# A change to a kernel

A Trainium2 kernel in raw Bass. Each change is traced through the code before it is run; then its result is given, and at the end why.

## The inputs

From the reference program:

~~~python
D_MODEL = 1024
BATCH = 1
SEQ = 512
DEPTH = 2
A_HEADS = 16
A_KV_HEADS = 4
A_HEAD_DIM = 64
A_REP = A_HEADS // A_KV_HEADS
IDX_HEADS = 8
IDX_DIM = 64
IDX_TOPK_MAX = 256
Q_BLOCK = 128
A_Q = A_HEADS * A_HEAD_DIM
A_KV = A_KV_HEADS * A_HEAD_DIM
A_IN = A_Q + 2 * A_KV + IDX_HEADS * IDX_DIM + IDX_DIM + IDX_HEADS
A_SPLITS = (A_Q, A_Q + A_KV, A_Q + 2 * A_KV, A_Q + 2 * A_KV + IDX_HEADS * IDX_DIM,
            A_Q + 2 * A_KV + IDX_HEADS * IDX_DIM + IDX_DIM)
B_HEADS = 4
B_DK = D_MODEL // 2 // B_HEADS
B_DV = D_MODEL // B_HEADS
B_GATE_RANK = 16
B_GATE_TAU = 16.0
B_CHUNK = 64
B_QK = B_HEADS * B_DK
B_V = B_HEADS * B_DV
B_IN = 2 * B_QK + 2 * B_V + B_GATE_RANK
B_SPLITS = (B_QK, 2 * B_QK, 2 * B_QK + B_V, 2 * B_QK + 2 * B_V)
D_FF = 4 * D_MODEL
ROPE_THETA = 500000.0
ROT_DIM = A_HEAD_DIM // 4
LN_EPS = 1e-5
RMS_EPS = 1e-6
DN_ALPHA = (2 * DEPTH) ** 0.25
DN_BETA = (8 * DEPTH) ** -0.25
N_A_LAYERS = (DEPTH + 1) // 2
N_B_LAYERS = DEPTH // 2
DEPTH_2 = 1
def setup_inputs(seed=0):
    out = dict(first_inputs(seed))
    for name, value in second_inputs(seed + 1).items():
        if name != "x":
            out[name + "_2"] = value
    return out
def setup_inputs(seed=0):
    import zlib
    import numpy as np
    out = dict(_drawn_inputs(seed))
    spreads = {}
    factors = {'b_b_a': 5.668,
     'b_g_norm': 8.0,
     'norm_mix_g_2': 8.0,
     'q_norm_g_2': 8.0,
     'k_norm_g_2': 8.0,
     'conv_b_2': 200.0,
     'mlstm_norm_g_2': 31.79,
     'norm_ffn_g_2': 11.503,
     'final_norm_g_2': 22.954}
    for name, (base, spread) in spreads.items():
        noise = np.random.default_rng([zlib.crc32(name.encode()), seed]).standard_normal(out[name].shape)
        drawn = base * np.exp(spread * noise) if base else spread * noise
        out[name] = jnp.asarray(drawn.astype(out[name].dtype))
    for name, factor in factors.items():
        out[name] = (out[name] * factor).astype(out[name].dtype)
    return out
~~~

## The kernel

This version passes the check below. Parts that the changes do not touch are left out, as marked.

~~~python
from contextlib import ExitStack
import numpy as np
import concourse.bass as bass
from concourse import mybir
F = mybir.dt.float32
R = mybir.dt.float32r
I32 = mybir.dt.int32
U8 = mybir.dt.uint8
ALU = mybir.AluOpType
ACT = mybir.ActivationFunctionType
AX = mybir.AxisListType.X
P = 128
T = 4
SEQ = 512
D = 1024
ALPHA = 4.0 ** 0.25
BIG = 1e30
NRAW = 3
NHL = 2
CH = 2048
LEVELS = [64, 32, 16, 8, 4, 2, 1]
C_ID, C_CB, C_CBT, C_ONE, C_INV, C_RC, C_RS = 0, 128, 256, 384, 512, 520, 776
C_END = 1032
# ... lines 24 to 33 left out
        tok = t * P + i
# ... lines 35 to 44 left out
class Line:
    def __init__(self, sem):
        self.sem, self.n, self.todo, self.seen = sem, 0, [], {}
    def put(self, after, fn, mark=True):
        for tok in after:
            if tok is None:
                continue
            sem, v = tok
            if self.seen.get(sem.name, 0) < v:
                self.seen[sem.name] = v
                self.todo.append(lambda e, s=sem, v=v: e.wait_ge(s, v))
        if not mark:
            self.todo.append(fn)
            return None
        self.n += 1
        self.todo.append(lambda e: fn(e).then_inc(self.sem, 1))
        return (self.sem, self.n)
    def last(self):
        return (self.sem, self.n)
def program(nc, x, positions, a_w_in, a_w_o, b_w_in, b_w_a2, b_b_a, b_g_norm, b_w_o, ln_mix_g, ln_mix_b,
# ... lines 65 to 68 left out
    with ctx:
        def sb(name, shape, dt=F):
            return ctx.enter_context(nc.sbuf_tensor(name, shape, dt))
        def sem(name):
            return ctx.enter_context(nc.semaphore(name))
# ... lines 74 to 76 left out
        raw = sb("raw", [P, NRAW, CH])
# ... lines 78 to 81 left out
        C = sb("C", [P, C_END])
        LM = sb("LM", [P, 8 * P], U8)
        gb = sb("gb", [P, 2048])
        A = sb("A", [P, 13344])
        small = sb("small", [P, 576])
# ... lines 87 to 92 left out
        bank = [ctx.enter_context(nc.psum_tensor(f"bank{i}", [P, 512], F)) for i in range(8)]
        PE, DVE, ACTE, POOL, SP = (Line(sem(n)) for n in ("s_pe", "s_dve", "s_act", "s_pool", "s_sp"))
        s_raw = [sem(f"s_raw{i}") for i in range(NRAW)]
        s_in = sem("s_in")
        s_gb = sem("s_gb")
        s_acc = sem("s_acc")
# ... lines 99 to 101 left out
        ones = C[:, C_ONE:C_ONE + P]
        CB = C[:, C_CB:C_CB + P]
        CBT = C[:, C_CBT:C_CBT + P]
        dumps = [0]
        def dump(name, ap, after):
            if dbg is None or name not in dbg:
                return
            dst = dbg[name]
            SP.put(after, lambda e: e.dma_start(dst, ap).then_inc(s_dbg, 16), mark=False)
            dumps[0] += 1
            SP.todo.append(lambda e, v=16 * dumps[0]: e.wait_ge(s_dbg, v))
        bfree = [None] * 8
        bnext = [0]
        held = set()
        def take(hold=False):
            while bnext[0] in held:
                bnext[0] = (bnext[0] + 1) % 8
            b = bnext[0]
            bnext[0] = (b + 1) % 8
            if hold:
                held.add(b)
            return b
        def v(fn, after=()):
            return DVE.put(after, fn)
        def a(fn, after=()):
            return ACTE.put(after, fn)
        def g(fn, after=()):
            return POOL.put(after, fn)
        def mm(out_, l, r, start, stop, after=(), mark=False):
            return PE.put(after, lambda e: e.matmul(out_, l, r, start=start, stop=stop), mark)
        def mm_group(out_, pairs, after=(), mark=True):
            tok = None
            for i, (l, r) in enumerate(pairs):
                tok = mm(out_, l, r, i == 0, i == len(pairs) - 1, after if i == 0 else (), mark and i == len(pairs) - 1)
            return tok
        def tr(out_, in_, idn, after=(), mark=False):
            return PE.put(after, lambda e: e.transpose(out_, in_, idn), mark)
        n_in = [0]
        def load(dst, src):
            n_in[0] += 1
            SP.put((), lambda e: e.dma_start(dst, src).then_inc(s_in, 16), mark=False)
        def col(n, w):
            return small[:, n:n + w]
        load(posi[:, :], posn)
        load(C[:, :], cst)
        for t in range(T):
            load(h[:, t, :], x[0, t * P:(t + 1) * P, :])
        load(A[:, 12288:13312], lmask)
        load(col(0, 80), cols[:, 0:80])
        load(col(256, 64), cols[:, 80:144])
        BA, CC, GM, GF, CVB = col(0, 4), col(8, 8), col(16, 8), col(24, 8), col(72, 8)
        CW = col(32, 40).rearrange("p (w k) -> p w k", k=8)
        GB = col(80, 16)
        load(GB, gate_b_2[0].partition_broadcast(P))
        SH1, SC1, SH2, SC2 = col(96, 8), col(104, 8), col(112, 8), col(120, 8)
        GC1, GC2 = col(240, 8), col(248, 8)
        LNC = {(n, i): col(256 + 16 * j + 8 * i, 8) for j, n in enumerate(("mg", "mb", "fg", "fb")) for i in range(2)}
        CS1, CS2 = col(128, 8), col(136, 8)
        S0 = (s_in, 16 * n_in[0])
        v(lambda e: e.tensor_copy(LM[:, :], A[:, 12288:13312]), [S0])
        chunks = []
        def plan(w, r0, nk, c0, nc_):
            chunks.append((w[r0:r0 + nk * P, c0:c0 + nc_].rearrange("(k p) n -> p k n", p=P), nk, nc_))
        def plan_tok(w, c0, n):
            if n <= 256:
                plan(w, 0, 8, c0, n)
            else:
                plan(w, 0, 4, c0, n)
                plan(w, 512, 4, c0, n)
        wa, wb, w2 = a_w_in[0], b_w_in[0], w_in_2[0]
        def plan_ada(n):
            plan(w_ada_2[0], (n % 8) * P, 1, (n // 8) * 2048, 2048)
        def plan_mlp(i):
            for n in range(9):
                if n < 8:
                    for q in range(2):
                        plan(mlp_w_up[i], 0, 8, n * 512 + q * 256, 256)
                        if i == 1:
                            plan_ada(3 * n + q)
                if i == 1 and n < 8:
                    plan_ada(3 * n + 2)
                if n > 0:
                    for c in range(2):
                        plan(mlp_w_down[i], (n - 1) * 512, 4, c * 512, 512)
        plan_tok(wa, 1536, 512)
        plan_tok(wa, 2048, 72)
        plan_tok(wa, 1024, 512)
# ... lines 189 to 206 left out
        plan_tok(w2, 2816, 16)
        core2 = [len(chunks)]
        plan_tok(w2, 2304, 512)
        plan_tok(w_out_2[0], 0, 512)
        plan_tok(w_out_2[0], 512, 512)
        FG = [(0, 4), (4, 4), (8, 4), (12, 4), (16, 4), (20, 2)]
        for n in range(len(FG) + 1):
            if n < len(FG):
                f0, nf = FG[n]
                for q in range(nf // 2):
                    plan(w_gate_2[0], 0, 8, (f0 + 2 * q) * P, 256)
                    plan(w_up_2[0], 0, 8, (f0 + 2 * q) * P, 256)
            if n > 0:
                f0, nf = FG[n - 1]
                for c in range(2):
                    plan(w_down_2[0], f0 * P, nf, c * 512, 512)
        used = [0]
        prepped = [0]
        loaded = [0]
        raw_free = [None] * NRAW
        hl_free = [None] * NHL
        ready = {}
        is_ada = set()
        pos = 0
        for n, (src, nk, ncol) in enumerate(chunks):
            if nk == 1:
                is_ada.add(n)
        waiting = []
        limit = [core2[0]]
        def fetch(i):
            if i >= len(chunks):
                return
            if i >= limit[0]:
                waiting.append(i)
                return
            src, nk, ncol = chunks[i]
            s = i % NRAW
            dst = raw[:, s, 0:nk * ncol].rearrange("p (k n) -> p k n", k=nk)
            SP.put([raw_free[s]], lambda e: e.dma_start(dst, src).then_inc(s_raw[s], 16), mark=False)
        def release(after):
            limit[0] = len(chunks)
            for s in range(NRAW):
                raw_free[s] = None
            SP.put(after, lambda e: None, mark=False)
            for i in list(waiting):
                fetch(i)
        def landed(i):
            return (s_raw[i % NRAW], 16 * (i // NRAW + 1))
        slot_of = {}
        nsplit = [0]
        def split_chunk(i):
            if i >= len(chunks) or i in is_ada:
                return
            src, nk, ncol = chunks[i]
            r, n = i % NRAW, nk * ncol
            s = nsplit[0] % NHL
            nsplit[0] += 1
            slot_of[i] = s
            t1 = a(lambda e: e.activation(wh[:, s, 0:n], raw[:, r, 0:n], ACT.Copy), [landed(i), hl_free[s]])
            t2 = v(lambda e: e.tensor_tensor(wl[:, s, 0:n], raw[:, r, 0:n], wh[:, s, 0:n].bitcast(F), ALU.subtract),
                   [landed(i), t1])
            raw_free[r] = t2
            ready[i] = t2
            fetch(i + NRAW)
        def next_chunk():
            i = used[0]
            used[0] += 1
            ahead = i + 1
            while ahead in is_ada:
                ahead += 1
            while prepped[0] <= ahead and prepped[0] < len(chunks):
                if prepped[0] < limit[0]:
                    split_chunk(prepped[0])
                elif prepped[0] == i or limit[0] == len(chunks):
                    raise AssertionError
                else:
                    break
                prepped[0] += 1
            src, nk, ncol = chunks[i]
            s = slot_of[i]
            H = wh[:, s, 0:nk * ncol].rearrange("p (k n) -> p k n", k=nk)
            L = wl[:, s, 0:nk * ncol].rearrange("p (k n) -> p k n", k=nk)
            return H, L, ready[i], s, nk, ncol
        def next_ada():
            i = used[0]
            used[0] += 1
            assert i in is_ada
            return i
        for i in range(NRAW):
            fetch(i)
        background = []
        def tick(n=1):
            for _ in range(n):
                for job in list(background):
                    if next(job, background) is background:
                        background.remove(job)
        def drain():
            while background:
                tick()
        def as_list(r):
            return r if isinstance(r, list) else [r] * 8
        def gemm_tok(n, hi, lo, ready_x, evac, ticks=0):
            bs = [take(True) for _ in range(T)]
            k0 = 0
            rx = as_list(ready_x)
            while k0 < 8:
                H, L, rw, s, nk, ncol = next_chunk()
                assert ncol == n, (ncol, n)
                for t in range(T):
                    for k in range(nk):
                        kk = k0 + k
                        X, Y = hi[:, kk, t * P:(t + 1) * P], lo[:, kk, t * P:(t + 1) * P]
                        o = bank[bs[t]][:, 0:n]
                        first, end = kk == 0, kk == 7
                        mm(o, X, H[:, k, :], first, False, [rw, rx[kk], bfree[bs[t]]] if first else [rw, rx[kk]])
                        mm(o, X, L[:, k, :], False, False)
                        tok = mm(o, Y, H[:, k, :], False, end, mark=(k == nk - 1))
                    if end:
                        bfree[bs[t]] = evac(t, bank[bs[t]][:, 0:n], tok)
# ... lines 326 to 329 left out
        def gemm_T(hi, lo, ready_x, evac, ticks=0):
            H, L, rw, s, nk, ncol = next_chunk()
            assert nk == 8
            rx = as_list(ready_x)
            for j in range(max(1, ncol // P)):
                w = min(P, ncol)
                b = take()
                o = bank[b][0:w, :]
                for k in range(8):
                    c = slice(j * P, j * P + w)
                    mm(o, H[:, k, c], hi[:, k, :], k == 0, False, [rw, rx[k], bfree[b]] if k == 0 else [rx[k]])
                    mm(o, L[:, k, c], hi[:, k, :], False, False)
                    tok = mm(o, H[:, k, c], lo[:, k, :], False, k == 7, mark=(k == 7))
                if (j + 1) * P >= ncol:
                    hl_free[s] = PE.last()
                bfree[b] = evac(j, o, tok)
                tick(ticks)
        def split(src, dh, dl, after):
            t1 = a(lambda e: e.activation(dh, src, ACT.Copy), after)
            return v(lambda e: e.tensor_tensor(dl, src, dh.bitcast(F), ALU.subtract), [t1])
        mid = [A[:, 12288:12800], A[:, 12800:13312]]
        def to_T(src, toks, scale=None, shift=None):
            out_ = []
            mf = [None, None]
# ... lines 354 to 370 left out
            return out_
        def rsqrt(dst, src, n, scale, eps, after, c0=0):
            vv, yy, aa = rsv[:, c0:c0 + n], rsy[:, c0:c0 + n], rsa[:, c0:c0 + n]
            t1 = v(lambda e: e.tensor_scalar(vv, src, scale, eps, ALU.mult, ALU.add), after)
            t2 = a(lambda e: e.activation(yy, vv, ACT.Ln), [t1])
            t3 = a(lambda e: e.activation(yy, yy, ACT.Exp, scale=-0.5), [t2])
            t4 = v(lambda e: e.tensor_tensor(aa, yy, yy, ALU.mult), [t3])
            t5 = v(lambda e: e.tensor_tensor(aa, aa, vv, ALU.mult), [t4])
            t6 = v(lambda e: e.tensor_scalar(aa, aa, -0.5, 1.5, ALU.mult, ALU.add), [t5])
            return v(lambda e: e.tensor_tensor(dst, yy, aa, ALU.mult), [t6])
        ngb = [0]
        def load_gb(dst, src, after):
            ngb[0] += 1
            POOL.put(after, lambda e: e.dma_start(dst, src).then_inc(s_gb, 16), mark=False)
            return (s_gb, 16 * ngb[0])
        ln_rs = small[:, 144:148]
        def ln_stats(t, q, tok):
            return v(lambda e: e.bn_stats(stats[:, t, q, :], h[:, t, q * 512:(q + 1) * 512]), [tok])
        def ln_rows(t, tok):
            ts = v(lambda e: e.bn_aggr(mv[:, t, :], stats[:, t, :, :].rearrange("p a b -> p (a b)")), [tok])
            k = rsqrt(ln_rs[:, t:t + 1], mv[:, t, 1:2], 1, 1.0, 1e-5, [ts], 32 + t)
            return v(lambda e: e.tensor_scalar(h[:, t, :], h[:, t, :], mv[:, t, 0:1], ln_rs[:, t:t + 1],
                                               ALU.subtract, ALU.mult), [k])
        def ln_load(gd, bd):
            free = [POOL.last()]
            load_gb(gb[:, 0:D], gd.partition_broadcast(P), free + [DVE.last(), ACTE.last(), PE.last()])
            return load_gb(gb[:, D:2 * D], bd.partition_broadcast(P), ())
        def ln_finish(nt, tg, gain, shift):
            xr_ = to_T(h, nt, gain, shift)
            read = PE.last()
            toks = []
            for t in range(T):
                k = g(lambda e, t=t: e.tensor_tensor(h[:, t, :], h[:, t, :], gb[:, 0:D], ALU.mult), [tg, read, nt[t]])
                toks.append(g(lambda e, t=t: e.tensor_tensor(h[:, t, :], h[:, t, :], gb[:, D:2 * D], ALU.add), [k]))
            return xr_, toks
        def residual_out(hi_ready, ht):
            toks = [None] * T
            for c in range(2):
                def evac(t, ps, tok, c=c):
                    hv = h[:, t, c * 512:(c + 1) * 512]
                    k = v(lambda e: e.scalar_tensor_tensor(hv, hv, ALPHA, ps, ALU.mult, ALU.add), [tok, ht[t]])
                    toks[t] = ln_stats(t, c, k)
                    if c:
                        toks[t] = ln_rows(t, toks[t])
                    return k
                gemm_tok(512, xh, xl, hi_ready, evac)
            return toks
        u_free = [None, None]
        def down(n, nf, u_ready, evac):
            bsel = n % 2
            for c in range(2):
                H, L, rw, s, nk, ncol = next_chunk()
                assert nk == nf
                for t in range(T):
                    b = take()
                    for f in range(nf):
                        X = uh[:, bsel, f, t * P:(t + 1) * P]
                        Y = ul[:, bsel, f, t * P:(t + 1) * P]
                        mm(bank[b][:, :], X, H[:, f, :], f == 0, False, [rw, u_ready, bfree[b]] if f == 0 else ())
                        mm(bank[b][:, :], X, L[:, f, :], False, False)
                        tok = mm(bank[b][:, :], Y, H[:, f, :], False, f == nf - 1, mark=(f == nf - 1))
                    bfree[b] = evac(n, t, c, bank[b][:, :], tok)
                hl_free[s] = PE.last()
            u_free[bsel] = PE.last()
        def mlp(x_ready, ht, between=lambda n: None, finish=None):
            toks = [None] * T
            urdy = {}
            rb = A[:, 0:2048].rearrange("p (n s) -> p n s", n=4)
            prev = [None] * 4
            def evac_down(n, t, c, ps, tok):
                hv = h[:, t, c * 512:(c + 1) * 512]
                if n == 0:
                    toks[t] = v(lambda e: e.scalar_tensor_tensor(hv, hv, ALPHA, ps, ALU.mult, ALU.add), [tok, ht[t]])
                else:
                    toks[t] = v(lambda e: e.tensor_tensor(hv, hv, ps, ALU.add), [tok, toks[t]])
                k = toks[t]
                if n == 7:
                    toks[t] = ln_stats(t, c, k)
                    if c:
                        toks[t] = (finish or ln_rows)(t, toks[t])
                return k
            for n in range(9):
                if n < 8:
                    for q in range(2):
                        def evac(j, ps, tok, q=q, n=n):
                            i = 2 * q + j
                            r = rb[:, i, :]
                            t1 = a(lambda e: e.activation(r, ps, ACT.Relu), [tok, prev[i]])
                            t2 = v(lambda e: e.tensor_tensor(r, r, r, ALU.mult), [t1])
                            prev[i] = urdy[n] = split(r, uh[:, n % 2, i, :], ul[:, n % 2, i, :], [t2, u_free[n % 2]])
                            return t1
                        gemm_T(xh, xl, x_ready, evac)
                        between(3 * n + q)
                    between(3 * n + 2)
                if n > 0:
                    down(n - 1, 4, urdy[n - 1], evac_down)
            return toks
        pf = small[:, 148:152]
        ang = small[:, 152:184]
        nn = small[:, 184:216]
        rot = sb("rot", [P, 2, T, 16])
        cosd, sind = rot[:, 0, :, :], rot[:, 1, :, :]
        t0 = v(lambda e: e.tensor_copy(pf, posi[:, :]), [S0])
        a3 = ang.rearrange("p (t k) -> p t k", t=T)
        n3 = nn.rearrange("p (t k) -> p t k", t=T)
        t0 = v(lambda e: e.tensor_tensor(a3, pf.unsqueeze(2).broadcast_to([P, T, 8]),
                                         C[:, C_INV:C_INV + 8].unsqueeze(1).broadcast_to([P, T, 8]), ALU.mult), [t0])
        MAGIC = 12582912.0
# ... lines 479 to 486 left out
        t1 = a(lambda e: e.activation(sind[:, :, 8:16], a3, ACT.Sin), [t0])
        t2 = a(lambda e: e.activation(n3, a3, ACT.Sin, scale=0.5), [t0, t1])
        t3 = v(lambda e: e.tensor_tensor(nn, nn, nn, ALU.mult), [t2])
        t3 = v(lambda e: e.tensor_scalar(cosd[:, :, 0:8], n3, -2.0, 1.0, ALU.mult, ALU.add), [t3])
        t3 = v(lambda e: e.tensor_scalar(cosd[:, :, 8:16], n3, -2.0, 1.0, ALU.mult, ALU.add), [t3])
        rot_ready = v(lambda e: e.tensor_scalar(sind[:, :, 0:8], sind[:, :, 8:16], -1.0, None, ALU.mult), [t1])
        def rotary(view, nh, after):
            ta = gb[:, 0:nh * 16 * T].rearrange("p (t g k) -> p t g k", t=T, k=16)
            tb = gb[:, 512:512 + nh * 16 * T].rearrange("p (t g k) -> p t g k", t=T, k=16)
            cv = cosd.unsqueeze(2).broadcast_to([P, T, nh, 16])
            sv = sind.unsqueeze(2).broadcast_to([P, T, nh, 16])
            x1 = v(lambda e: e.tensor_tensor(ta, view[:, :, :, 0:16], cv, ALU.mult), after)
            x2 = v(lambda e: e.tensor_tensor(tb[:, :, :, 0:8], view[:, :, :, 8:16], sv[:, :, :, 0:8], ALU.mult), after)
            x3 = v(lambda e: e.tensor_tensor(tb[:, :, :, 8:16], view[:, :, :, 0:8], sv[:, :, :, 8:16], ALU.mult), after)
            return v(lambda e: e.tensor_tensor(view[:, :, :, 0:16], ta, tb, ALU.add), [x1, x2, x3])
        def turn(view, nt, dst, after, scale=None):
            last = []
            for j in range(nt):
                b = take()
                for t in range(T):
                    tok = tr(bank[b][:, t * P:(t + 1) * P], view[:, t, j * P:(j + 1) * P], ident,
                             [bfree[b]] + list(after), mark=(t == T - 1))
                d = dst[:, j, :]
                bfree[b] = a(lambda e, b=b, d=d: e.activation(d, bank[b][:, :], ACT.Copy), [tok])
                last.append(bfree[b])
            return last[-1]
        xr = to_T(h, [S0] * T)
# ... lines 514 to 523 left out
        def ev_tmp(t, ps, tok):
            k = a(lambda e: e.activation(tmp[:, t, :], ps, ACT.Copy), [tok])
            ev.append(k)
            return k
# ... lines 528 to 531 left out
        def ev_ik(t, ps, tok):
            for q in range(2):
                a(lambda e, q=q: e.activation(kd1[:, t, q * 64:(q + 1) * 64], ps[:, 0:64], ACT.Copy), [tok])
            k = a(lambda e: e.activation(iw[:, t, :], ps[:, 64:72], ACT.Copy, scale=8.0 ** -0.5))
            ev.append(k)
            return k
# ... lines 538 to 592 left out
        def ev_kv(t, ps, tok):
            kv_ = kd[:, t, :].rearrange("p (g q k) -> p g q k", g=4, q=2)
            pk = ps[:, 0:256].rearrange("p (g k) -> p g k", g=4)
            for q in range(2):
                a(lambda e, q=q: e.activation(kv_[:, :, q, :], pk, ACT.Copy), [tok, scored])
            k = a(lambda e: e.activation(vt[:, t, :], ps[:, 256:512], ACT.Copy))
            ev.append(k)
            return k
# ... lines 601 to 605 left out
            def ev_q(t, ps, tok):
                k = a(lambda e: e.activation(tmp[:, t, :], ps, ACT.Copy), [tok])
                ev.append(k)
                return k
# ... lines 610 to 616 left out
        def attend(bufs, PTs, qv, kv_, vv_, nheads, grp, causal, ready_, emit_o):
            nmx, sm, rc = (att[:, q, 0:nheads, :] for q in range(3))
            N = nheads * T
            NB = len(bufs)
# ... lines 621 to 643 left out
            def norm_(i):
                hd, t = i // T, i % T
                n = P * (t + 1) if causal else SEQ
                pb = bufs[i % NB][:, 0:n]
                k = v(lambda e: e.reciprocal(rc[:, hd, t:t + 1], sm[:, hd, t:t + 1]), [st[i]["e"]])
                st[i]["n"] = v(lambda e: e.tensor_scalar(pb, pb, rc[:, hd, t:t + 1], None, ALU.mult), [k])
# ... lines 650 to 667 left out
            def out_(hd):
                half = slice(64 * (hd % 2), 64 * (hd % 2) + 64)
                PT = PTs[hd % len(PTs)]
# ... lines 671 to 693 left out
        def emit_a(j, ps, tok):
            k = split(ps, xh[:, j, :], xl[:, j, :], [tok])
            oo.append(k)
            return k
# ... lines 698 to 703 left out
        nt = residual_out(oo, [S0] * T)
        xr, ht = ln_finish(nt, tg, LNC["mg", 0], LNC["mb", 0])
        tg = ln_load(ln_mlp_g[0], ln_mlp_b[0])
        nt = mlp(xr, ht)
        xr, ht = ln_finish(nt, tg, LNC["fg", 0], LNC["fb", 0])
# ... lines 709 to 715 left out
        ST = gb[:, 1024:2048].rearrange("p (h n) -> p h n", h=4)
# ... lines 717 to 722 left out
        def ev_al(j, ps, tok):
            al.append(a(lambda e: e.activation(alow, ps, ACT.Copy), [tok]))
            return al[-1]
# ... lines 726 to 733 left out
        t1 = a(lambda e: e.activation(z2, zz, ACT.Abs), [zt])
        t1 = a(lambda e: e.activation(z2, z2, ACT.Exp, scale=-1.0), [t1])
        t1 = v(lambda e: e.tensor_scalar(z2, z2, 1.0, None, ALU.add), [t1])
        t1 = a(lambda e: e.activation(z2, z2, ACT.Ln), [t1])
        t1 = v(lambda e: e.scalar_tensor_tensor(zz, zz, 0.0, z2, ALU.min, ALU.subtract), [t1])
# ... lines 739 to 744 left out
            def ev_qk(j, ps, tok, n=n):
                i = 2 * n + j
                dst = gq[:, i, :] if i < 4 else gk_[:, i - 4, :]
                sc = 128.0 ** -0.5 if i < 4 else 1.0
                qk_r.append(a(lambda e: e.activation(dst, ps, ACT.Copy, scale=sc), [tok]))
                return qk_r[-1]
# ... lines 751 to 756 left out
        def levels():
# ... lines 758 to 760 left out
            def blk(x4, s):
                return x4.rearrange("p h (n two s) -> p h n two s", two=2, s=s)
# ... lines 763 to 775 left out
            def mul_(i):
                c, n = units[i]
                if n == 7:
                    return
                s = LEVELS[n]
                cs = slice(c * P, (c + 1) * P)
                w_, q4, k4 = blk(wb[i % 4], s), blk(gq[:, :, cs], s), blk(gk_[:, :, cs], s)
                v(lambda e: e.tensor_tensor(w_[:, :, :, 1, :], w_[:, :, :, 1, :], q4[:, :, :, 1, :], ALU.mult),
                  [st[i]["e"], qk_done])
                st[i]["m"] = v(lambda e: e.tensor_tensor(w_[:, :, :, 0, :], w_[:, :, :, 0, :], k4[:, :, :, 0, :],
                                                         ALU.mult), [st[i]["e"], qk_done])
            def pe_(i):
                c, n = units[i]
                cs = slice(c * P, (c + 1) * P)
                b = take(True)
                for q in range(4):
                    l, r = (gk_[:, q, cs], gq[:, q, cs]) if n == 7 else (wb[i % 4][:, q, :], wb[i % 4][:, q, :])
                    tok = mm(bank[b][:, q * P:(q + 1) * P], l, r, True, True,
                             [bfree[b], qk_done if n == 7 else st[i]["m"]], q == 3)
                wfree[i % 4] = tok
                st[i]["p"], st[i]["b"] = tok, b
            def put_(i):
                c, n = units[i]
                b = st[i]["b"]
                AT = ATs[c]
                if n == 0:
                    at[c] = v(lambda e: e.memset(AT, 0.0), gb_free + [al[0], ta2, PE.last()])
                mk = LM[:, n * P:(n + 1) * P].unsqueeze(1).broadcast_to([P, 4, P])
                pv = bank[b][:, :].rearrange("p (h s) -> p h s", h=4)
                at[c] = bfree[b] = v(lambda e: e.copy_predicated(AT, mk, pv), [st[i]["p"], at[c]])
                held.discard(b)
            N = len(units)
# ... lines 808 to 819 left out
            def ev_v(t, ps, tok, n=n):
                vr = a(lambda e: e.activation(gv[:, t, n * 512:(n + 1) * 512], ps, ACT.Copy), [tok, b_ready])
                qk_r.append(vr)
                return vr
# ... lines 824 to 830 left out
        def decays(c):
            cs = slice(c * P, (c + 1) * P)
            QE, KD = wb[c % 2], wb[2 + c % 2]
# ... lines 834 to 847 left out
        for c in range(4):
            if c < 3:
                decays(c + 1)
            QE, KD, AT = wb[c % 2], wb[2 + c % 2], ATs[c]
# ... lines 852 to 887 left out
            o_done.append(k2)
        rs = small[:, 216:232]
        rr = rsqrt(rs, ssq[:, :, :].rearrange("p t h -> p (t h)"), 16, 1.0 / 256, 1e-6, [o_done[-1]])
        gnb = gb[:, 0:256]
        tg = load_gb(gnb, b_g_norm[0].partition_broadcast(P), [PE.last(), DVE.last(), ACTE.last()])
        yt = [None] * T
        for t in range(T):
# ... lines 895 to 899 left out
        sgf = [None, None]
        sg_free = [PE.last(), DVE.last()]
        ns = [0]
        def gate_with(dst, ps, tok, after, silu):
            i = ns[0] % 2
            ns[0] += 1
            e_ = sg[i]
            k1 = a(lambda e: e.activation(e_, ps, ACT.Silu if silu else ACT.Sigmoid), [tok, sgf[i]] + sg_free)
            k5 = v(lambda e: e.tensor_tensor(dst, dst, e_, ALU.mult), [k1, after])
            sgf[i] = k5
            return k1, k5
        for n in range(2):
            def ev_r(t, ps, tok, n=n):
                k1, yt[t] = gate_with(gv[:, t, n * 512:(n + 1) * 512], ps, tok, yt[t], True)
                return k1
            gemm_tok(512, xh, xl, xr, ev_r)
        xr = to_T(gv, yt)
        tg = ln_load(ln_mix_g[1], ln_mix_b[1])
        nt = residual_out(xr, ht)
        xr, ht = ln_finish(nt, tg, LNC["mg", 1], LNC["mb", 1])
        cond = small[:, 232:240]
        t1 = a(lambda e: e.activation(cond, CC, ACT.Exp, scale=-1.0), [S0])
        t1 = v(lambda e: e.tensor_scalar(cond, cond, 1.0, None, ALU.add), [t1])
        t1 = v(lambda e: e.reciprocal(cond, cond), [t1])
        cond_ready = v(lambda e: e.tensor_tensor(cond, cond, CC, ALU.mult), [t1])
        acc = A[:, 4096:6144]
        s_k = [None]
        acc_free = [None]
        mod_cols = [SH1, SC1, GC1, SH2, SC2, GC2]
        def ada(n):
            r, kt = n // 8, n % 8
            if kt == 0:
                k = v(lambda e: e.memset(acc, 0.0), [acc_free[0], PE.last() if r == 0 else None])
                POOL.put([k], lambda e: e.dma_start(acc[0:1, :], b_ada_2[0:1, r * 2048:(r + 1) * 2048]).then_inc(s_acc, 16),
                         mark=False)
                s_k[0] = (s_acc, 16 * (r + 1))
            i = next_ada()
            rw = raw[:, i % NRAW, :]
            k = v(lambda e: e.scalar_tensor_tensor(acc, rw, cond[:, kt:kt + 1], acc, ALU.mult, ALU.add),
                  [landed(i), s_k[0], cond_ready])
            s_k[0] = raw_free[i % NRAW] = k
            fetch(i + NRAW)
            if kt == 7:
                b = take()
                for j in range(16):
                    tok = mm(bank[b][:, j:j + 1], acc[:, j * P:(j + 1) * P], ones[:, 0:1], True, True, [bfree[b], k], j == 15)
                acc_free[0] = tok
                for q in range(2):
                    dst = mod_cols[2 * r + q]
                    bfree[b] = v(lambda e, dst=dst, q=q: e.tensor_copy(dst, bank[b][:, 8 * q:8 * q + 8]), [tok])
        def rms_row(t, dst, tok, junk):
            k = a(lambda e: e.activation(junk, h[:, t, :], ACT.Square, accum_out=ssq[:, t, 0:1]), [tok, ACTE.last()])
            k = rsqrt(ln_rs[:, t:t + 1], ssq[:, t, 0:1], 1, 1.0 / D, 1e-6, [k], 32 + t)
            return v(lambda e: e.tensor_scalar(dst[:, t, :], h[:, t, :], ln_rs[:, t:t + 1], None, ALU.mult), [k])
        xn = A[:, 6144:10240].rearrange("p (t n) -> p t n", t=T)
        tg = ln_load(ln_mlp_g[1], ln_mlp_b[1])
        def finish3(t, tok):
            ts = v(lambda e: e.bn_aggr(mv[:, t, :], stats[:, t, :, :].rearrange("p a b -> p (a b)")), [tok])
            k = v(lambda e: e.scalar_tensor_tensor(h[:, t, :], h[:, t, :], mv[:, t, 0:1], gb[:, 0:D], ALU.subtract,
                                                   ALU.mult), [ts, tg])
            k1 = rsqrt(ln_rs[:, t:t + 1], mv[:, t, 1:2], 1, 1.0, 1e-5, [ts], 32 + t)
            ht2[t] = v(lambda e: e.scalar_tensor_tensor(h[:, t, :], h[:, t, :], ln_rs[:, t:t + 1], gb[:, D:2 * D],
                                                        ALU.mult, ALU.add), [k, k1])
            return rms_row(t, xn, ht2[t], A[:, 10240:11264])
        ht2 = [None] * T
        nt = mlp(xr, ht, ada, finish3)
        ht = ht2
        md = DVE.last()
        t1 = v(lambda e: e.tensor_scalar(CS1, SC1, 1.0, None, ALU.add), [md])
        cs1 = v(lambda e: e.tensor_tensor(CS1, CS1, GM, ALU.mult), [t1])
        t1 = v(lambda e: e.tensor_scalar(CS2, SC2, 1.0, None, ALU.add), [md])
        cs2 = v(lambda e: e.tensor_tensor(CS2, CS2, GF, ALU.mult), [t1])
        xr = to_T(xn, [cs1] * T, CS1, SH1)
        ym = A[:, 0:2048].rearrange("p (t n) -> p t n", t=T)
        qT2 = A[:, 2048:4096].rearrange("p (j s) -> p j s", j=4)
        kT2 = A[:, 4096:5120].rearrange("p (j s) -> p j s", j=2)
        v2 = A[:, 5120:5632].rearrange("p (t n) -> p t n", t=T)
        mqk = A[:, 5632:9728].rearrange("p (j s) -> p j s", j=8)
        vx = A[:, 9728:11808].rearrange("p (t h n) -> p t h n", t=T, h=4)
        tm = A[:, 9728:11776].rearrange("p (t n) -> p t n", t=T)
        tm2 = A[:, 0:2048].rearrange("p (t n) -> p t n", t=T)
        kd2 = A[:, 11808:12832].rearrange("p (t n) -> p t n", t=T)
        gqn, gkn = col(320, 64), col(384, 64)
        load_gb(gqn, q_norm_g_2[0].partition_broadcast(P), ())
        tgq = load_gb(gkn, k_norm_g_2[0].partition_broadcast(P), ())
        s32 = sb("s32", [P, 32])
        def norm_rope(x4, w4, nh, gain, after, done):
            k = v(lambda e: e.tensor_tensor(w4.rearrange("p t g k -> p (t g k)"), x4.rearrange("p t g k -> p (t g k)"),
                                            x4.rearrange("p t g k -> p (t g k)"), ALU.mult), after)
            k = v(lambda e: e.tensor_reduce(s32[:, 0:T * nh].rearrange("p (t g) -> p t g", t=T), w4, AX, ALU.add), [k])
            yield
            k = rsqrt(s32[:, 0:T * nh], s32[:, 0:T * nh], T * nh, 1.0 / 64, 1e-6, [k])
            yield
            rsb = s32[:, 0:T * nh].rearrange("p (t g) -> p t g", t=T).unsqueeze(3).broadcast_to([P, T, nh, 64])
            k = v(lambda e: e.tensor_tensor(x4, x4, rsb, ALU.mult), [k])
            yield
            gn = gain.unsqueeze(1).broadcast_to([P, T * nh, 64])
            x3 = x4.rearrange("p t g k -> p (t g) k")
            k = v(lambda e: e.tensor_tensor(x3, x3, gn, ALU.mult), [k, tgq])
            for t in range(T):
                yield
                rcv = C[:, C_RC + t * 64:C_RC + t * 64 + 64].unsqueeze(1).broadcast_to([P, nh, 64])
                rsv_ = C[:, C_RS + t * 64:C_RS + t * 64 + 64].rearrange("p (r a k) -> p r a k", r=2, a=2)
                xv = x4[:, t].rearrange("p g (r a k) -> p g r a k", r=2, a=2)
                wv = w4[:, t].rearrange("p g (r a k) -> p g r a k", r=2, a=2)
                for q in range(2):
                    sv = rsv_[:, :, q, :].unsqueeze(1).broadcast_to([P, nh, 2, 16])
                    k1 = v(lambda e, wv=wv, xv=xv, sv=sv, q=q: e.tensor_tensor(wv[:, :, :, q, :], xv[:, :, :, 1 - q, :], sv,
                                                                             ALU.mult), [k])
                k2 = v(lambda e, t=t, rcv=rcv: e.tensor_tensor(x4[:, t], x4[:, t], rcv, ALU.mult), [k1])
                k3 = v(lambda e, t=t: e.tensor_tensor(x4[:, t], x4[:, t], w4[:, t], ALU.add), [k1, k2])
            done.append(k3)
        ev = []
        def ev_q2(t, ps, tok):
            ev.append(a(lambda e: e.activation(tm[:, t, :], ps, ACT.Copy), [tok]))
            return ev[-1]
        gemm_tok(512, xh, xl, xr, ev_q2)
        qd, kdn = [], []
        background.append(norm_rope(tm.rearrange("p t (g k) -> p t g k", k=64), tm2.rearrange("p t (g k) -> p t g k", k=64),
                                    8, gqn, [ev[-1]], qd))
        evk = []
        def ev_k2(t, ps, tok):
            kk = kd2[:, t, :].rearrange("p (g q k) -> p g q k", g=2, q=2)
            pk = ps[:, 0:128].rearrange("p (g k) -> p g k", g=2)
            for q in range(2):
                a(lambda e, q=q: e.activation(kk[:, :, q, :], pk, ACT.Copy), [tok])
            evk.append(a(lambda e: e.activation(v2[:, t, :], ps[:, 128:256], ACT.Copy), [tok]))
            return evk[-1]
        gemm_tok(256, xh, xl, xr, ev_k2, 1)
        def rope_k():
            while not qd:
                yield
            yield from norm_rope(kd2.rearrange("p t (g k) -> p t g k", k=64),
                                 A[:, 0:1024].rearrange("p (t g k) -> p t g k", t=T, k=64), 4, gkn, [evk[-1], qd[0]], kdn)
# ... lines 1034 to 1039 left out
            def ev_c(j, ps, tok, n=n):
                i = 2 * n + j
                pad, y_ = pads[i % 2], mqk[:, i, :]
                k0 = a(lambda e: e.activation(pad[:, 2:514], ps, ACT.Copy), [tok, pfr[i % 2]])
                k = v(lambda e: e.tensor_scalar(y_, pad[:, 0:512], CW[:, 0, i:i + 1], CVB[:, i:i + 1], ALU.mult, ALU.add),
                      [k0, S0])
                for w in range(1, 5):
                    k = v(lambda e, w=w: e.scalar_tensor_tensor(y_, pad[:, w:w + 512], CW[:, w, i:i + 1], y_,
                                                               ALU.mult, ALU.add), [k])
                pfr[i % 2] = k
                cvt.append(a(lambda e: e.activation(y_, y_, ACT.Silu), [k]))
                return k0
# ... lines 1052 to 1060 left out
        def ev_v2(t, ps, tok):
            ev.append(a(lambda e: e.activation(vx[:, t, :, 0:128], ps.rearrange("p (h n) -> p h n", h=4), ACT.Copy),
                        [tok, q2r]))
            return ev[-1]
# ... lines 1065 to 1068 left out
        def ev_g(t, ps, tok):
            ev.append(v(lambda e: e.tensor_tensor(gg[:, t, :], ps, GB, ALU.add), [tok, S0]))
            return ev[-1]
# ... lines 1072 to 1084 left out
        SCL = 128.0 ** -0.5
# ... lines 1086 to 1132 left out
            def start(m):
                hh, d = jobs[m]
                bM = take(True)
                sel = ident[32 * d:32 * d + 4, 32 * d + hh:32 * d + hh + 1].broadcast_to([4, P])
                mtok = mm(bank[bM][:, :], sel, Mr[d], True, True, [bfree[bM], mrdy[d]], True)
                mk = CBT if d == 0 else CB
                for s in range(T):
                    c = slice(s * P, (s + 1) * P)
                    k = v(lambda e, s=s, c=c: e.scalar_tensor_tensor(Dd[:, c], bank[bM][:, c], acol[:, d, s, hh:hh + 1], mk,
                                                                     ALU.subtract, ALU.min, reverse0=True),
                          [mtok, cols[1], dd_free] + core0)
                bMs[m] = (bM, a(lambda e: e.activation(Dd, Dd, ACT.Exp), [k]))
# ... lines 1145 to 1202 left out
        def emit_2(j, ps, tok):
            y2.append(split(ps, uh[:, 0, j, :], ul[:, 0, j, :], [tok]))
            return y2[-1]
# ... lines 1206 to 1232 left out
        def ev_o(t, ps, tok):
            k1, yt[t] = gate_with(ym[:, t, :], ps, tok, yt[t], False)
            return k1
# ... lines 1236 to 1255 left out
        nt = [None] * T
# ... lines 1257 to 1260 left out
            def ev_w(t, ps, tok, c=c):
                m = mo[t % 2]
                k0 = v(lambda e: e.tensor_tensor(m, ps, G1[:, c * 512:(c + 1) * 512], ALU.mult),
                       [tok, G_ready, DVE.last()])
                hv = h[:, t, c * 512:(c + 1) * 512]
                ht[t] = v(lambda e: e.tensor_tensor(hv, hv, m, ALU.add), [k0, ht[t]])
                if c:
                    nt[t] = rms_row(t, xo, ht[t], junk)
                return k0
            gemm_tok(512, uh[:, :, :, :].rearrange("p a f s -> p (a f) s"), ul[:, :, :, :].rearrange("p a f s -> p (a f) s"),
                     yr, ev_w)
        xr = to_T(xo, nt, CS2, SH2)
# ... lines 1273 to 1279 left out
        LASTF = len(FG) - 1
        def ev_down(n, t, c, ps, tok):
# ... lines 1282 to 1287 left out
            if n == LASTF:
# ... lines 1289 to 1291 left out
                if c:
                    k = rms_row(t, facc, ht[t], junk)
                    k = v(lambda e: e.tensor_tensor(facc[:, t, :], facc[:, t, :], fg, ALU.mult), [k, tfg])
                    SP.put([k], lambda e: e.dma_start(out[0, t * P:(t + 1) * P, :], facc[:, t, :]).then_inc(s_out, 16),
                           mark=False)
            return k0
# ... lines 1298 to 1301 left out
                    def ev_gate(j, ps, tok):
                        i = 2 * (nu[0] % 4) + j
                        gx = ub[:, i, :]
                        gt[j] = a(lambda e: e.activation(gx, ps, ACT.Silu), [tok, uf[i]])
                        return gt[j]
                    def ev_up(j, ps, tok, q=q, n=n):
                        i = 2 * (nu[0] % 4) + j
                        gx = ub[:, i, :]
                        k1 = v(lambda e: e.tensor_tensor(gx, gx, ps, ALU.mult), [tok, gt[j]])
                        fi = 2 * q + j
                        uf[i] = urdy[n] = split(gx, uh[:, n % 2, fi, :], ul[:, n % 2, fi, :], [k1, u_free[n % 2]])
                        return k1
# ... lines 1314 to 1318 left out
        SP.put([(s_out, 16 * T)], lambda e: None, mark=False)
        assert used[0] == len(chunks), (used[0], len(chunks))
        block = ctx.enter_context(nc.Block())
        @block.sync
        def _(e):
            for f in SP.todo:
                f(e)
        @block.gpsimd
        def _(e):
            for f in POOL.todo:
                f(e)
        @block.scalar
        def _(e):
            for f in ACTE.todo:
                f(e)
        @block.tensor
        def _(e):
            for f in PE.todo:
                f(e)
        @block.vector
        def _(e):
            for f in DVE.todo:
                f(e)
NAMES = ["x", "positions", "a_w_in", "a_w_o", "b_w_in", "b_w_a2", "b_b_a", "b_g_norm", "b_w_o", "ln_mix_g", "ln_mix_b",
         "mlp_w_up", "mlp_w_down", "ln_mlp_g", "ln_mlp_b", "c_2", "w_ada_2", "b_ada_2", "norm_mix_g_2", "w_in_2",
         "q_norm_g_2", "k_norm_g_2", "conv_w_2", "conv_b_2", "gate_b_2", "mlstm_norm_g_2", "w_out_2", "norm_ffn_g_2",
         "w_gate_2", "w_up_2", "w_down_2", "final_norm_g_2"]
def packed(inputs):
    def by_part(a):
        return np.asarray(a).reshape(-1, P).T
    pad = np.zeros((P, 4), np.float32)
    cols = [by_part(inputs["b_b_a"]), pad, by_part(inputs["c_2"]), by_part(inputs["norm_mix_g_2"]),
            by_part(inputs["norm_ffn_g_2"]), by_part(inputs["conv_w_2"]), by_part(inputs["conv_b_2"])]
    cols += [by_part(inputs[n][i]) for n in ("ln_mix_g", "ln_mix_b", "ln_mlp_g", "ln_mlp_b") for i in range(2)]
    return np.ascontiguousarray(np.concatenate(cols, 1)), np.ascontiguousarray(by_part(inputs["positions"]))
def kernel(**inputs):
    import concourse.bacc as bacc
    from concourse.bass_utils import run_bass_kernel_spmd
    nc = bacc.Bacc("TRN2", target_bir_lowering=False, num_devices=1)
    arrays, args = {}, []
    given = {n: np.ascontiguousarray(inputs[n]) for n in NAMES}
    given["cst"], given["lmask"] = constants()
    given["cols"], given["posn"] = packed(inputs)
    for name, arr in given.items():
        arrays["in_" + name] = arr
        args.append(nc.dram_tensor("in_" + name, arr.shape, mybir.dt.from_np(arr.dtype), kind="ExternalInput").ap())
    out = nc.dram_tensor("out_0", (1, SEQ, D), F, kind="ExternalOutput").ap()
    program(nc, *args, out)
    r = run_bass_kernel_spmd(nc, [arrays], core_ids=[0])
    return r.results[0]["out_0"]
~~~

## The check

Each version is built for the chip and then run in the instruction-level simulator with its race detector on. The run must end, and the outputs must be finite and agree with the reference within bounds. A version can fail by a data race, a semaphore race, a deadlock, NaN or inf, wrong values, a read of memory that it has not written, or a refusal by the build. The simulator fills memory that was never written with NaN and refuses most reads of bytes that still belong to an earlier tile. The race detector takes semaphore waits and drains, with what follows from them, as order. Queue order serves between TensorE's matmuls and transposes, except in the row-tile case below; on another engine it does not order a compute instruction's write after an earlier compute instruction's read, whatever the distance. It also counts as data races, when nothing orders them, two engines on one PSUM bank and 32-partition quadrant, reads included; two matmuls from different row tiles of one tiling mode into one bank and quadrant; and two Pool instructions in which different Q7 cores both read or both write the same 16 partitions, the cores being counted from each operand's start partition. A wait on an engine's compute instruction covers its earlier compute instructions. Most reads of SBUF or PSUM bytes last written under another tensor's name are refused, padding included.

## Change 1, to the kernel above

~~~diff
--- before.py
+++ after.py
@@ -149,6 +149,8 @@
         load(A[:, 12288:13312], lmask)
         load(col(0, 80), cols[:, 0:80])
         load(col(256, 64), cols[:, 80:144])
+        load(col(448, 48), cols[:, 144:192])
+        BADA = col(448, 48)
         BA, CC, GM, GF, CVB = col(0, 4), col(8, 8), col(16, 8), col(24, 8), col(72, 8)
         CW = col(32, 40).rearrange("p (w k) -> p w k", k=8)
         GB = col(80, 16)
@@ -169,17 +171,19 @@
                 plan(w, 0, 4, c0, n)
                 plan(w, 512, 4, c0, n)
         wa, wb, w2 = a_w_in[0], b_w_in[0], w_in_2[0]
+        ada_of = {}
         def plan_ada(n):
+            ada_of[len(chunks)] = n
             plan(w_ada_2[0], (n % 8) * P, 1, (n // 8) * 2048, 2048)
         def plan_mlp(i):
             for n in range(9):
                 if n < 8:
                     for q in range(2):
                         plan(mlp_w_up[i], 0, 8, n * 512 + q * 256, 256)
-                        if i == 1:
-                            plan_ada(3 * n + q)
-                if i == 1 and n < 8:
-                    plan_ada(3 * n + 2)
+                        if i == 0:
+                            plan_ada(2 * n + q)
+                        elif q == 0:
+                            plan_ada(16 + n)
                 if n > 0:
                     for c in range(2):
                         plan(mlp_w_down[i], (n - 1) * 512, 4, c * 512, 512)
@@ -226,11 +230,6 @@
         raw_free = [None] * NRAW
         hl_free = [None] * NHL
         ready = {}
-        is_ada = set()
-        pos = 0
-        for n, (src, nk, ncol) in enumerate(chunks):
-            if nk == 1:
-                is_ada.add(n)
         waiting = []
         limit = [core2[0]]
         def fetch(i):
@@ -255,7 +254,8 @@
         slot_of = {}
         nsplit = [0]
         def split_chunk(i):
-            if i >= len(chunks) or i in is_ada:
+            if i in ada_of:
+                ada(i, ada_of[i])
                 return
             src, nk, ncol = chunks[i]
             r, n = i % NRAW, nk * ncol
@@ -270,9 +270,11 @@
             fetch(i + NRAW)
         def next_chunk():
             i = used[0]
-            used[0] += 1
+            while i in ada_of:
+                i += 1
+            used[0] = i + 1
             ahead = i + 1
-            while ahead in is_ada:
+            while ahead in ada_of:
                 ahead += 1
             while prepped[0] <= ahead and prepped[0] < len(chunks):
                 if prepped[0] < limit[0]:
@@ -287,11 +289,32 @@
             H = wh[:, s, 0:nk * ncol].rearrange("p (k n) -> p k n", k=nk)
             L = wl[:, s, 0:nk * ncol].rearrange("p (k n) -> p k n", k=nk)
             return H, L, ready[i], s, nk, ncol
-        def next_ada():
-            i = used[0]
-            used[0] += 1
-            assert i in is_ada
-            return i
+        cond = small[:, 232:240]
+        t1 = a(lambda e: e.activation(cond, CC, ACT.Exp, scale=-1.0), [S0])
+        t1 = v(lambda e: e.tensor_scalar(cond, cond, 1.0, None, ALU.add), [t1])
+        t1 = v(lambda e: e.reciprocal(cond, cond), [t1])
+        cond_ready = v(lambda e: e.tensor_tensor(cond, cond, CC, ALU.mult), [t1])
+        acc = A[:, 4096:6144]
+        s_k = [None]
+        mod_cols = [SH1, SC1, GC1, SH2, SC2, GC2]
+        def ada(i, n):
+            r, kt = n // 8, n % 8
+            rw = raw[:, i % NRAW, :]
+            if kt == 0:
+                k = v(lambda e: e.tensor_scalar(acc, rw, cond[:, 0:1], None, ALU.mult), [landed(i), PE.last(), cond_ready])
+            else:
+                k = v(lambda e: e.scalar_tensor_tensor(acc, rw, cond[:, kt:kt + 1], acc, ALU.mult, ALU.add),
+                      [landed(i), s_k[0]])
+            s_k[0] = raw_free[i % NRAW] = k
+            fetch(i + NRAW)
+            if kt == 7:
+                b = take()
+                for j in range(16):
+                    tok = mm(bank[b][:, j:j + 1], acc[:, j * P:(j + 1) * P], ones[:, 0:1], True, True, [bfree[b], k], j == 15)
+                for q in range(2):
+                    dst, bc = mod_cols[2 * r + q], BADA[:, 16 * r + 8 * q:16 * r + 8 * q + 8]
+                    bfree[b] = v(lambda e, dst=dst, q=q, bc=bc: e.tensor_tensor(dst, bank[b][:, 8 * q:8 * q + 8], bc,
+                                                                               ALU.add), [tok])
         for i in range(NRAW):
             fetch(i)
         background = []
@@ -432,7 +455,7 @@
                     bfree[b] = evac(n, t, c, bank[b][:, :], tok)
                 hl_free[s] = PE.last()
             u_free[bsel] = PE.last()
-        def mlp(x_ready, ht, between=lambda n: None, finish=None):
+        def mlp(x_ready, ht, finish=None):
             toks = [None] * T
             urdy = {}
             rb = A[:, 0:2048].rearrange("p (n s) -> p n s", n=4)
@@ -460,8 +483,6 @@
                             prev[i] = urdy[n] = split(r, uh[:, n % 2, i, :], ul[:, n % 2, i, :], [t2, u_free[n % 2]])
                             return t1
                         gemm_T(xh, xl, x_ready, evac)
-                        between(3 * n + q)
-                    between(3 * n + 2)
                 if n > 0:
                     down(n - 1, 4, urdy[n - 1], evac_down)
             return toks
@@ -917,36 +938,6 @@
         tg = ln_load(ln_mix_g[1], ln_mix_b[1])
         nt = residual_out(xr, ht)
         xr, ht = ln_finish(nt, tg, LNC["mg", 1], LNC["mb", 1])
-        cond = small[:, 232:240]
-        t1 = a(lambda e: e.activation(cond, CC, ACT.Exp, scale=-1.0), [S0])
-        t1 = v(lambda e: e.tensor_scalar(cond, cond, 1.0, None, ALU.add), [t1])
-        t1 = v(lambda e: e.reciprocal(cond, cond), [t1])
-        cond_ready = v(lambda e: e.tensor_tensor(cond, cond, CC, ALU.mult), [t1])
-        acc = A[:, 4096:6144]
-        s_k = [None]
-        acc_free = [None]
-        mod_cols = [SH1, SC1, GC1, SH2, SC2, GC2]
-        def ada(n):
-            r, kt = n // 8, n % 8
-            if kt == 0:
-                k = v(lambda e: e.memset(acc, 0.0), [acc_free[0], PE.last() if r == 0 else None])
-                POOL.put([k], lambda e: e.dma_start(acc[0:1, :], b_ada_2[0:1, r * 2048:(r + 1) * 2048]).then_inc(s_acc, 16),
-                         mark=False)
-                s_k[0] = (s_acc, 16 * (r + 1))
-            i = next_ada()
-            rw = raw[:, i % NRAW, :]
-            k = v(lambda e: e.scalar_tensor_tensor(acc, rw, cond[:, kt:kt + 1], acc, ALU.mult, ALU.add),
-                  [landed(i), s_k[0], cond_ready])
-            s_k[0] = raw_free[i % NRAW] = k
-            fetch(i + NRAW)
-            if kt == 7:
-                b = take()
-                for j in range(16):
-                    tok = mm(bank[b][:, j:j + 1], acc[:, j * P:(j + 1) * P], ones[:, 0:1], True, True, [bfree[b], k], j == 15)
-                acc_free[0] = tok
-                for q in range(2):
-                    dst = mod_cols[2 * r + q]
-                    bfree[b] = v(lambda e, dst=dst, q=q: e.tensor_copy(dst, bank[b][:, 8 * q:8 * q + 8]), [tok])
         def rms_row(t, dst, tok, junk):
             k = a(lambda e: e.activation(junk, h[:, t, :], ACT.Square, accum_out=ssq[:, t, 0:1]), [tok, ACTE.last()])
             k = rsqrt(ln_rs[:, t:t + 1], ssq[:, t, 0:1], 1, 1.0 / D, 1e-6, [k], 32 + t)
@@ -962,7 +953,7 @@
                                                         ALU.mult, ALU.add), [k, k1])
             return rms_row(t, xn, ht2[t], A[:, 10240:11264])
         ht2 = [None] * T
-        nt = mlp(xr, ht, ada, finish3)
+        nt = mlp(xr, ht, finish3)
         ht = ht2
         md = DVE.last()
         t1 = v(lambda e: e.tensor_scalar(CS1, SC1, 1.0, None, ALU.add), [md])
@@ -980,7 +971,7 @@
         tm2 = A[:, 0:2048].rearrange("p (t n) -> p t n", t=T)
         kd2 = A[:, 11808:12832].rearrange("p (t n) -> p t n", t=T)
         gqn, gkn = col(320, 64), col(384, 64)
-        load_gb(gqn, q_norm_g_2[0].partition_broadcast(P), ())
+        load_gb(gqn, q_norm_g_2[0].partition_broadcast(P), [md])
         tgq = load_gb(gkn, k_norm_g_2[0].partition_broadcast(P), ())
         s32 = sb("s32", [P, 32])
         def norm_rope(x4, w4, nh, gain, after, done):
@@ -1350,6 +1341,7 @@
     cols = [by_part(inputs["b_b_a"]), pad, by_part(inputs["c_2"]), by_part(inputs["norm_mix_g_2"]),
             by_part(inputs["norm_ffn_g_2"]), by_part(inputs["conv_w_2"]), by_part(inputs["conv_b_2"])]
     cols += [by_part(inputs[n][i]) for n in ("ln_mix_g", "ln_mix_b", "ln_mlp_g", "ln_mlp_b") for i in range(2)]
+    cols.append(by_part(inputs["b_ada_2"]))
     return np.ascontiguousarray(np.concatenate(cols, 1)), np.ascontiguousarray(by_part(inputs["positions"]))
 def kernel(**inputs):
     import concourse.bacc as bacc
~~~

### Trace

1. The diff, hunk by hunk.
- Loads: a new DMA `cols[:, 144:192]` into `small[:, 448:496]` (`BADA`), one more increment of `s_in`.
- `plan_ada`/`plan_mlp`: `ada_of` maps chunk index to n. Ada chunks 0..15 go into the first MLP (`2 * n + q`), 16..23 into the second (`16 + n`, `q == 0`).
- `is_ada` removed.
- `split_chunk` calls `ada(i, ada_of[i])`; the `i >= len(chunks)` guard goes.
- `next_chunk` skips ada indices.
- `next_ada` removed. `cond`, `acc = A[:, 4096:6144]` and a new `ada` move up. No memset, no Pool DMA, no `s_acc`; the bias is added on the way out of PSUM.
- `mlp` loses `between` (two hunks); the old `ada` block goes; the call becomes `mlp(xr, ht, finish3)`.
- The `gqn` load on `s_gb` now waits on `md`.
- `packed` appends `by_part(b_ada_2)`.

2. Packing. The first list gives 4+4+8+8+8+40+8 = 80 columns, matching `cols[:, 0:80]`. Four names × 2 layers × 8 = 64 gives 144. `b_ada_2` holds 3 × 2048 = 6144 values, so 48 columns, 144:192. Column m, partition p is bias element 128m+p. Matmul j of round r leaves output 2048r+128j+p in `bank[b][p, j]`. `BADA[:, 16r+8q : 16r+8q+8]` pairs with bank columns 8q..8q+8, so m = 16r+j. For r=2, q=1 this is columns 40:48, ending at `small` column 496 of 576. The indices agree.

3. Is `BADA` landed before its read? The load stands above `S0 = (s_in, 16 * n_in[0])`, so `S0` counts it and waits for the full total. DVE waits on `S0` in `tensor_copy(LM...)`, its first printed instruction. The printed uses of `small` end at `gkn = col(384, 64)`, column 448, so no printed line overlaps 448:496.

4. `cond` moved up. ACT `Exp` waits on `S0`, and each DVE step waits on the previous token. Columns 232:240 lie between `rs` (216:232) and `GC1` (240:248). `SH1`, `SC1`, `GC1`, `SH2` (96:120, 240:248) are now written in the first MLP and must survive layer B; printed layer B lines write `small` only at 216:232 and `ln_rs` 144:148. The attention, top-k, decay and gate lines are left out, so their use of `small` cannot be read.

5. Chunk walk, first MLP, with u the index of up(0,0). The plan is u up, u+1 ada0, u+2 up, u+3 ada1, u+4 up(1,0), u+5 ada2, u+6 up, u+7 ada3, u+8 and u+9 down.
- The last `w_o` chunk has `ahead = u`, so no ada is issued inside `residual_out`.
- `next_chunk` for u: `ahead` skips u+1 to u+2; ada0 is issued, then u+2 is split.
- Next call: `used[0] = u+1` skips to u+2, `ahead = u+4`; ada1, split u+4.
- For u+6: ada3, split u+8.
Exactly one weight chunk is split ahead, into the slot whose `hl_free[s]` the previous gemm set, so `NHL = 2` suffices. The loop test `prepped[0] < len(chunks)` replaces the removed guard. The last chunk is a `w_down_2` chunk, so `used[0] == len(chunks)` holds.

6. Raw slots. Every index passes once through `split_chunk`, and both branches set `raw_free[i % 3]` before `fetch(i + NRAW)`. For ada0: read of slot (u+1)%3 after `landed(u+1)`, `raw_free = k`, and the DMA for u+4 waits on `k`. Only one DMA is in flight per `s_raw[s]`, so `16 * (i // NRAW + 1)` is met by one transfer only.

7. Can the earlier issue point form a cycle? Ada at kt=0 waits on `PE.last()`, a token already queued whose own waits are DVE and ACT instructions queued earlier. At kt=7 (ada7 at n=3,q=1; ada15 at n=7,q=1; ada23 at n=7,q=0 of the second MLP) the 16 matmuls enter the PE queue before the current chunk's matmuls and wait on `k` and `bfree[b]`. `k` needs `landed(i)`, whose fetch waited on chunk i−3, split or accumulated earlier on DVE. All edges point backwards in trace order.

8. `acc` without the memset. At kt=0 `tensor_scalar(acc, rw, cond[:, 0:1], ...)` writes all 128 × 2048 before any read, so nothing stale is read. For kt 1..7 the read-modify-write waits on `s_k[0]`; the Trainium skill ("VectorE: DVE Perf Modes") says the DRAIN alone does not make a same-engine read after write safe and names a semaphore as one cure.
- ada8 overwrites what ada7's matmuls read. `acc_free` is gone, but the j=15 matmul is marked and `PE.last()` is that token or later. Those matmuls waited on `k`, so ada7's DVE write is covered too.
- ada0 overwrites layer A scratch. `PE.last()` comes from `to_T(h, nt, ...)` in `ln_finish`, which takes the `nt` tokens; these follow the `residual_out` matmuls, which waited on `oo`, the splits at the end of attention. Earlier DVE, ACT and PE accesses lie behind that chain.
- ada16 overwrites layer B scratch through the same chain, via `to_T(gv, yt)` and `residual_out(xr, ht)`.
- Inside `mlp`, `A` is touched at 0:2048, and by `finish3` at 6144:11264; neither meets 4096:6144.
- After ada15, n=7's remaining gemms, both last `down` calls and `ln_finish` follow on PE before layer B starts.

9. PSUM. `b = take()` in `ada` runs inside `next_chunk`, which `gemm_T` and `down` call before their own `take()`, and `take` skips held banks. The matmuls wait on `bfree[b]`. Each writes one column with start and stop; the Trainium skill ("PSUM — Partial Sum Buffer") says a start clears bits and not data, so columns 0..15 all keep their values. Both DVE reads wait on `tok`, and `bfree[b]` ends as the second read, which covers the first. The new `tensor_tensor` has one PSUM input and one SBUF input, fp32, 128 × 8, both from partition 0, within the limit of one PSUM tensor input.

10. Readers of the six columns. `CS1`/`CS2` wait on `md = DVE.last()` taken after the second MLP, which covers ada23's writes to `SC2` and `GC2`. `to_T(xn, [cs1] * T, CS1, SH1)` follows `cs1`.

11. Waits lost with the old block. Pool used to wait on the three memsets between the `ln_load(ln_mlp_g[1], ...)` DMAs and the `gqn` load. Without them the `gqn` and `gkn` increments could fill `s_gb` up to `tg`, the hazard of shared counts in the Trainium skill ("DMA: Bandwidth & Descriptors"). The new `[md]` holds Pool until DVE has finished `finish3`, whose `[ts, tg]` wait has then passed. `gkn` is issued after that same wait, and `tgq` asks for both loads.

12. Names and values. `ada` is defined after `take`, `fetch`, `ones` and the columns, and before the first `next_chunk`. No printed line rebinds `acc` or `cond`. The sum over partitions plus the bias equals the old sum with the bias in row 0, up to fp32 rounding. SBUF allocation does not grow.

13. Weighing. No printed line shows a fault. The riskiest new access is the kt=0 overwrite of `acc` with no `acc_free`, closed by `[landed(i), PE.last(), cond_ready]`; next is the `s_gb` count, closed by `[md]`. The remaining doubt is the longer life of `small` columns 96:120, 232:248 and 448:496 across lines left out. The version is expected to pass.

Verdict before the run: it passes the check (chance of passing: 82 in 100).

### Result

The version passed the check.

## Why change 1 passed

A near version failed with a semaphore race:

~~~text
SemaphoreRace: DVE (I-13846) waits for semaphore $109 s_gb >= 160, which can be met by Pool (I-568) (incremented it to 144), Pool (I-569) (incremented it to 160) and also by Pool (I-570) (incremented it to 176), Pool (I-571) (incremented it to 192): on hardware the wait may pass after either.
~~~

From that version to this one:

~~~diff
--- before.py
+++ after.py
@@ -972,5 +972,5 @@
         kd2 = A[:, 11808:12832].rearrange("p (t n) -> p t n", t=T)
         gqn, gkn = col(320, 64), col(384, 64)
-        load_gb(gqn, q_norm_g_2[0].partition_broadcast(P), ())
+        load_gb(gqn, q_norm_g_2[0].partition_broadcast(P), [md])
         tgq = load_gb(gkn, k_norm_g_2[0].partition_broadcast(P), ())
         s32 = sb("s32", [P, 32])
~~~

The weakest place was the shared counter `s_gb`. `ln_load(ln_mlp_g[1], ln_mlp_b[1])` issues two Pool DMAs; `finish3` first waits on their total in `[ts, tg]`. The `gqn` and `gkn` loads raise the same semaphore. The Trainium skill ("DMA: Bandwidth & Descriptors") states the rule: with several DMAs in flight on one semaphore, later increments can fill a wait before the earlier data has landed.

The near version had `()` on the `gqn` load. Its message shows four Pool increments, to 144, 160, 176, 192, and a DVE wait for 160: likely gain, bias, `gqn`, `gkn`, and the `tg` wait. Message and skill page agree. With `[md]`, taken as `DVE.last()` after `mlp(xr, ht, finish3)`, Pool issues neither load until that wait has passed, so only the first two can meet 160.

The original kernel also had `()`. There Pool waited on each `memset(acc, 0.0)`, all traced before `finish3`. The likely protection (not run): the later memsets followed DVE waits on `s_acc`, raised by Pool DMAs issued after the two `gb` loads, and that page says such an increment lands after the engine's earlier writes. The change removed that chain.

The pass settles nothing about the chip.

The trace in hindsight. The forecast was right. Step 11 decided it: it named the `s_gb` hazard and closed it with `[md]`, though step 13 ranked it second, behind the `acc` overwrite. Step 11 did not show how the old memset waits protected the count; they precede the `tg` wait, so the link likely ran through `s_acc`. Steps 3 and 4 rested on left-out uses of `small`; step 8 rested on the left-out bodies of `to_T` and `attend`. The pass settles, for the simulator, that `small` columns 96:120, 232:248 and 448:496 survive those lines and that the kt=0 write to `acc` is ordered.

To carry over. When a block of waits is removed from a queue that issues DMAs on a shared semaphore, check for each wait value that the increments of the next DMAs on that semaphore are ordered after the wait or after the increments that the wait counts.
